# A change to a kernel

A Trainium2 kernel in raw Bass. Each change is traced through the code before it is run; then its result is given, and at the end why.

## The inputs

From the reference program:

~~~python
D_MODEL = 2048
BATCH = 1
SEQ = 512
DEPTH = 1
DEC_BATCH = 8
DEC_SEQ = 4
PAST_LEN = 4096
PAGE_SIZE = 128
HEAD_DIM = 64
ATT_WIDTH = D_MODEL // 4
ATT_HEADS = ATT_WIDTH // HEAD_DIM
ATT_KV_HEADS = ATT_HEADS // 4
ATT_GROUP = ATT_HEADS // ATT_KV_HEADS
ATT_KV_WIDTH = ATT_KV_HEADS * HEAD_DIM
WINDOW = 128
N_BUCKETS = 32
MAX_DISTANCE = 128
POOL_WIDTH = D_MODEL // 4
POOL_WINDOWS = (2, 4, 8, 16)
POOL_GROUPS = len(POOL_WINDOWS)
POOL_GROUP_DIM = POOL_WIDTH // POOL_GROUPS
POOL_BUF = max(POOL_WINDOWS) - 1
GLA_HEADS = 4
GLA_VALUE_WIDTH = D_MODEL // 2
GLA_KEY_WIDTH = GLA_VALUE_WIDTH // 2
GLA_DK = GLA_KEY_WIDTH // GLA_HEADS
GLA_DV = GLA_VALUE_WIDTH // GLA_HEADS
GLA_GATE_RANK = 16
GLA_GATE_TAU = 16.0
GLA_CHUNK = 32
MIX_WIDTH = ATT_WIDTH + POOL_WIDTH + GLA_VALUE_WIDTH
IN_SPLITS = (ATT_WIDTH, ATT_KV_WIDTH, ATT_KV_WIDTH, POOL_WIDTH,
             GLA_KEY_WIDTH, GLA_KEY_WIDTH, GLA_VALUE_WIDTH, GLA_VALUE_WIDTH)
N_MOD = 6
EPS = 1e-6
def setup_inputs(seed: int = 0) -> dict:
    key = jax.random.key(seed)
    ks = jax.random.split(key, 24)
    f32 = jnp.float32
    def nrm(k, shape, s=1.0):
        return jax.random.normal(k, shape, f32) * s
    lb = min(WINDOW, PAST_LEN)
    return {
        'x_prompt': nrm(ks[0], (BATCH, SEQ, D_MODEL)),
        'x_sample': nrm(ks[1], (DEC_BATCH, DEC_SEQ, D_MODEL)),
        'cache_win_k': nrm(ks[2], (DEPTH, DEC_BATCH, lb, ATT_KV_HEADS, HEAD_DIM)),
        'cache_win_v': nrm(ks[3], (DEPTH, DEC_BATCH, lb, ATT_KV_HEADS, HEAD_DIM)),
        'state_pool': nrm(ks[4], (DEPTH, DEC_BATCH, POOL_BUF, POOL_WIDTH)),
        'state_gla': nrm(ks[5], (DEPTH, DEC_BATCH, GLA_HEADS, GLA_DK, GLA_DV), 4.0),
        'c_prompt': nrm(ks[6], (BATCH, D_MODEL)),
        'c_sample': nrm(ks[7], (DEC_BATCH, D_MODEL)),
        'w_ada': nrm(ks[8], (DEPTH, D_MODEL, N_MOD * D_MODEL), 0.5 * D_MODEL ** -0.5),
        'b_ada': nrm(ks[9], (DEPTH, N_MOD * D_MODEL), 0.02),
        'g_mix': 1.0 + nrm(ks[10], (DEPTH, D_MODEL), 0.05),
        'g_ffn': 1.0 + nrm(ks[11], (DEPTH, D_MODEL), 0.05),
        'w_in': nrm(ks[12], (DEPTH, D_MODEL, IN_WIDTH), D_MODEL ** -0.5),
        'w_out': nrm(ks[13], (DEPTH, MIX_WIDTH, D_MODEL), MIX_WIDTH ** -0.5),
        'rel_bias': nrm(ks[14], (N_BUCKETS, ATT_HEADS), 0.5),
        'sinks': nrm(ks[15], (DEPTH, ATT_HEADS)),
        'w_pool': nrm(ks[16], (DEPTH, POOL_GROUPS, POOL_GROUP_DIM, POOL_GROUP_DIM), POOL_GROUP_DIM ** -0.5),
        'pool_scale': 1.0 + nrm(ks[17], (DEPTH, POOL_WIDTH), 0.1),
        'w_a2': nrm(ks[18], (DEPTH, GLA_GATE_RANK, GLA_KEY_WIDTH), GLA_GATE_RANK ** -0.5),
        'b_a2': nrm(ks[19], (DEPTH, GLA_KEY_WIDTH), 0.1),
        'g_gla': 1.0 + nrm(ks[20], (DEPTH, GLA_VALUE_WIDTH), 0.05),
        'w_gu': nrm(ks[21], (DEPTH, D_MODEL, 2 * D_FF), D_MODEL ** -0.5),
        'w_down': nrm(ks[22], (DEPTH, D_FF, D_MODEL), D_FF ** -0.5),
        'g_final': 1.0 + nrm(ks[23], (D_MODEL,), 0.05),
    }
def setup_inputs(seed=0):
    import zlib
    import numpy as np
    out = dict(_drawn_inputs(seed))
    spreads = {}
    factors = {'g_ffn': 4.081, 'rel_bias': 4.451, 'sinks': 23.727, 'pool_scale': 4.315, 'g_gla': 8.0}
    for name, (base, spread) in spreads.items():
        noise = np.random.default_rng([zlib.crc32(name.encode()), seed]).standard_normal(out[name].shape)
        drawn = base * np.exp(spread * noise) if base else spread * noise
        out[name] = __import__('jax').numpy.asarray(drawn.astype(out[name].dtype))
    for name, factor in factors.items():
        out[name] = (out[name] * factor).astype(out[name].dtype)
    return out
~~~

## The kernel

This version passes the check below. Parts that the changes do not touch are left out, as marked.

~~~python
from contextlib import ExitStack
import numpy as np
import concourse.bass as bass
from concourse import mybir
F32 = mybir.dt.float32
F32R = mybir.dt.float32r
I32 = mybir.dt.int32
ALU = mybir.AluOpType
ACT = mybir.ActivationFunctionType
AX_X = mybir.AxisListType.X
P = 128
D = 2048
KT = D // P
SEQ, DEC_B, DEC_T = 512, 8, 4
HPT, HST = SEQ // 2, DEC_B * DEC_T // 2
HT = HPT + HST
NT = 2 * HT
# ... lines 18 to 22 left out
CH = 32
# ... lines 24 to 26 left out
DFF = 5632
FT = DFF // P
FC = 4
NFC = FT // FC
EPS = 1e-6
NEG = -1e30
NSEQ = 1 + DEC_B * DEC_T
LO_AT = 32
HU = 1024
# ... lines 36 to 43 left out
V_OUT = V_HEAD + 4 * V_HEAD_STEP
V_FFN = V_OUT + 2 * KT
V_CHUNK = 2 * 2 * FC + KT * FC // 8
V_END = V_FFN + V_CHUNK * NFC
# ... lines 48 to 65 left out
A_FIRST, N_HB = 8, 2 * len(A_ROWS)
# ... lines 67 to 73 left out
DOWN = KT // 2
STEPS = FT + 3 * DOWN
OPS = 7
# ... lines 77 to 79 left out
OPENS = (True, True, False, True, False, False, True)
QUARTER = (0, 3, 1, 4, 2, 5, 6)
# ... lines 82 to 88 left out
    out, at = {}, 0
# ... lines 90 to 93 left out
PRM, PRM_N = offsets([("g_mix", KT), ("g_ffn", KT), ("g_final", KT), ("b_ada", 96),
                      ("sinks", 8), ("sinks_dec", 4), ("c", KT * 9)])
CST, CST_N = offsets([("ident", P), ("sel", NSEQ), ("chunk_reset", NT), ("chunk_mask", P), ("dec_mask", 32),
                      ("dec_rows", DEC_B), ("dec_cols", DEC_B * 32), ("pool_inv", 64), ("ones", P), ("eps", 1)])
HP_AT, HP_N = offsets([("w_pool", P), ("w_a2", P), ("b_a2", 1), ("g_gla", 2), ("pool_scale", 1)])
MSK, MSK_N = offsets([("keep", 256), ("neg", 256), ("keep_dec", 320), ("neg_dec", 320)])
class At:
    def __init__(self, base):
        self.base = base
    def __add__(self, k):
        return At(self.base + k)
    def val(self, plus=0):
        return self.base + plus
    def div(self, m, scale=1, plus=0):
        return self.base // m * scale + plus
    def mod(self, m):
        return self.base % m
# ... lines 111 to 124 stand in the diff
    with ExitStack() as ctx:
        program(nc, ctx, ins, outs)
def program(nc, ctx, ins, outs):
    base = (nc.sbuf_base + 31) // 32 * 32
    tile_b = NT * 4
    spot = [base]
    def sb(name, shape, dt=F32, at=None):
        n = int(np.prod(shape[1:])) * 4
        if at is None:
            at = spot[0]
            spot[0] = (at + n + 31) // 32 * 32
        return nc.alloc_sbuf_tensor_at(name, shape, dt, offset=at)
    PR = sb("PR", [P, PRM["c"][0]])
    SC = sb("SC", [P, 32])
    TB = sb("TB", [P, 1])
    mod_at = spot[0]
    MOD = sb("MOD", [P, 4 * KT, NSEQ])
    CS = sb("CS", [P, KT, CP])
    ADAR = sb("ADAR", [P, HB])
    SEL = sb("SEL", [P, NSEQ])
    NS = sb("NS", [P, 12])
    cn_at = spot[0]
    CN = sb("CN", [P, CST_N])
    hs_at = spot[0]
    HH = sb("HH", [P, KT, NT], F32R)
    HL = sb("HL", [P, KT, NT], F32R)
    mix_at = spot[0]
    MIX = sb("MIX", [P, KT, NT])
    raw_at = spot[0]
    RW = [sb(f"RW{i}", [P, HU]) for i in range(RAW)]
    WL = [sb(f"WL{i}", [P, HU], F32R, at=raw_at + 4 * HU * i) for i in range(RAW)]
    wh_at = spot[0]
    WH = [sb(f"WH{i}", [P, HU], F32R) for i in range(HIS)]
    ar_at = spot[0]
    AR = [sb(f"AR{i}", [P, HU]) for i in range(AS)]
    k_at = spot[0]
    KTT = sb("KTT", [P, NT])
    VTT = sb("VTT", [P, NT])
    VTK = sb("VTK", [P, NB + 1, P])
    GA = sb("GA", [P, NT])
    d_at = spot[0]
    QX0 = [sb(f"QX0{i}", [P, NT]) for i in range(4)]
    AC0 = sb("AC0", [P, NT])
    RN0 = sb("RN0", [P, NT])
    TM0 = [sb(f"TM0{i}", [P, NT]) for i in range(4)]
    ADA0 = sb("ADA0", [P, 512])
    CIN = sb("CIN", [P, KT * 9])
    end0 = spot[0]
    spot[0] = mix_at + 8 * tile_b
# ... lines 174 to 176 left out
    assert spot[0] <= mix_at + KT * tile_b
    spot[0] = d_at
# ... lines 179 to 191 left out
    mk_at = spot[0]
    MK = sb("MK", [P, MSK_N])
    attn_end = spot[0]
    spot[0] = k_at
    GQ = sb("GQ", [P, NT])
    GK = sb("GK", [P, NT])
    KDT = sb("KDT", [P, NB + 1, P])
    spot[0] = d_at
    v_at = spot[0]
    GV = [sb(f"GV{i}", [P, NT]) for i in range(2)]
    GG = [sb(f"GG{i}", [P, NT], at=v_at + i * tile_b) for i in range(2)]
    GVT = sb("GVT", [P, NB + 1, DV])
    gb_at = spot[0]
    GB = sb("GB", [P, NT])
    GT = sb("GT", [P, NT])
    OT = sb("OT", [P, NB, DV], at=gb_at)
    EB = sb("EB", [P, NT])
    en_at = spot[0]
    EN = sb("EN", [P, NT])
    ED = sb("ED", [P, NT])
# ... lines 212 to 215 left out
    SS = [sb(f"SS{i}", [P, DV]) for i in range(2)]
    SD = sb("SD", [P, DEC_B, DV])
    assert spot[0] >= mk_at
    ATT = sb("ATT", [P, NB, P])
    ATD = sb("ATD", [32, 32])
    HP = sb("HP", [P, HP_N])
    gla_end = spot[0]
    x1_at = (nc.sbuf_usable_end - KT * tile_b) // 32 * 32
    X1 = sb("X1", [P, KT, NT], at=x1_at)
    assert max(attn_end, gla_end, end0) <= nc.sbuf_usable_end, (attn_end, gla_end, end0, nc.sbuf_usable_end)
    half_b = HT * 4
    part_b = KT // 2 * half_b
    HS = sb("HS", [P, 7, 2, KT // 2, HT], F32R, at=hs_at)
    hs_end = hs_at + 14 * part_b
    spot[0] = hs_at + 10 * part_b
    QX = [sb(f"QX{i}", [P, NT]) for i in range(2)]
    AC = sb("AC", [P, NT])
    RN = sb("RN", [P, NT])
    QXF = [sb(f"QXF{i}", [P, NT], at=hs_at + i * part_b + 6 * half_b) for i in range(2)]
    ACF, RNF = (sb(n, [P, NT], at=hs_at + i * part_b + 6 * half_b) for n, i in (("ACF", 2), ("RNF", 3)))
    GR = [sb(f"GR{i}", [P, 4, HU], at=at) for i, at in enumerate((ar_at, wh_at))]
    dead_at = mod_at + 2 * KT * NSEQ * 4
    dead_end = cn_at + 4 * CST["ones"][0]
    WO = [[sb(f"WO{i}{part}", [P, HU], F32R, at=at) for part, at in enumerate(pair)]
          for i, pair in enumerate(((k_at, k_at + 4 * HU), (hs_end, dead_at + 8 * HU), (dead_at + 4 * HU, dead_at)))]
    W16, W167 = (sb(n, [P, HT], at=hs_end + 4 * HU + i * half_b) for i, n in enumerate(("W16", "W167")))
    W1, W5 = (sb(n, [P, HT], at=k_at + 8 * HU + i * half_b) for i, n in enumerate(("W1", "W5")))
    assert hs_end + 4 * HU + 2 * half_b <= wh_at and dead_at + 12 * HU <= dead_end
    assert k_at == ar_at + 16 * HU and k_at + 8 * HU + 2 * half_b <= x1_at
    X1_FREE = 3
    X1_BACK = (0, X1_FREE, X1_FREE + 1, 8, KT)
    spot[0] = x1_at + X1_FREE * tile_b
    AF = [sb("AF0", [P, NT])]
    SG = [sb(f"SG{i}", [P, HT]) for i in range(2)]
    AF += [sb(f"AF{i}", [P, NT]) for i in (1, 2)]
    TT = sb("TT", [P, 4, HT])
# ... lines 252 to 258 stand in the diff
        a, b = PRM[name]
        return PR[:, a:b]
    def cst(name):
        a, b = CST[name]
        return CN[:, a:b]
    ident, ones = cst("ident"), cst("ones")
    eps = cst("eps")
    def halves(ap):
        return ap.rearrange("p (a n) -> p a n", a=2)
    def pair(ap, stride, n):
        return bass.AP(ap.tensor, ap.offset, [ap.ap[0], [stride, 2], [1, n]], runtime_checks=ap.runtime_checks,
                       dep_tracking_offset=ap.dep_tracking_offset)
    def prompt(ap):
        return pair(ap, HPT + 2 * HST, HPT)
    def decode(ap):
# ... lines 274 to 280 left out
    names = (
# ... lines 282 to 284 left out
        "xsq acc sum_done rms rstd nrm nrm_aff nrm_dec h_hi h_lo "
# ... lines 286 to 296 left out
        "x1_tmp x1_done x1_acc x1_sq x1_out "
        "hs_hi hs_lo t1_made t2_made t3_made t4_made "
        "combined w_hi w_lo w_used copied c11_read gate_b sums taken "
        "t_made af_hi af_lo parts_out "
        "table fin y_out").split()
    S = {n: ctx.enter_context(nc.semaphore(n)) for n in names}
# ... lines 303 to 305 left out
    quarter_in = [ctx.enter_context(nc.semaphore(f"quarter_in{i}")) for i in range(7)]
# ... lines 307 to 311 left out
    def weight_part(s, at):
        x, n = GR[s % 2], slots(s)
        return x[:, at, :] if s < FT else x[:, 0:n, 256 * at:256 * at + 256]
    def operand(n):
        s = n // OPS
        return weight_part(s, (PLACE_UP if s < FT else PLACE_DOWN)[n % OPS])
    def split_part(n, part):
        s, x = n // OPS, WO[n % 3][part]
        return x[:, :] if s < FT else x[:, 0:256 * slots(s)].rearrange("p (s c) -> p s c", c=256)
    def raw_ready(e, n):
        s, i = n // OPS, n % OPS
# ... lines 323 to 329 left out
    def hs_piece(q, part, h):
        return HS[:, q, part, 4 * h:4 * h + 4, :]
# ... lines 332 to 335 left out
    def _(sp):
        lo, up = PRM["c"]
        sp.dma_start(CIN[:, :], ins["params"][:, lo:up]).then_inc(S["small_in"], 16)
        sp.dma_start(PR[:, :], ins["params"][:, 0:lo]).then_inc(S["small_in"], 16)
        sp.dma_start(CN[:, :], ins["consts"]).then_inc(S["small_in"], 16)
        lo, up = CST["sel"]
        for a in (0, 64):
            sp.dma_start(SEL[a:a + 64, :], ins["consts"][0:64, lo:up]).then_inc(S["small_in"], 16)
        def load(v):
            if v.base >= RAW:
                sp.wait_ge(S["used"], v.val(1 - RAW))
            sp.dma_start(RW[v.mod(RAW)][:, :], ins["weights"][row(v)]).then_inc(raw[v.mod(RAW)], 16)
        def load_ada(n):
            if n >= AS:
                sp.wait_ge(S["ada_used"], n - AS + 1)
            at = ada_in[n % AS]
            if n < ADA_V * A_FIRST:
                sp.dma_start(AR[n % AS][:, :], ins["weights"][n]).then_inc(at, 16)
                return
            x, s = divmod(n - ADA_V * A_FIRST, AS)
            r, c = A_ROWS[x // 2] + 2 * s, x % 2 * HB
            for w in range(2):
                sp.dma_start(AR[n % AS][:, 2 * HB * w:2 * HB * w + 2 * HB].rearrange("p (k n) -> p k n", k=2),
# ... lines 359 to 362 left out
        for n in range(ADA_V * A_FIRST):
            if n == AS:
                sp.dma_start(MIX[:, :, :], ins["xT"]).then_inc(S["x_in"], 16)
# ... lines 366 to 371 left out
        for t in range(T_OUT):
            if t >= T_W["q0"] and t % 2 == 0 and t != T_W["ga"]:
                x += 1
                if x < N_HB:
                    load_half(x)
            load(At(t + RAW))
        def load_group(s):
            if s == 0:
                sp.wait_ge(S["ada_used"], ADA_V * A_FIRST + AS * N_HB)
            elif s == 1:
                sp.wait_ge(S["used"], T_FFN)
            else:
                sp.wait_ge(S["w_lo"], OPS * (s - 1))
            for j, r in enumerate(rows_of(s)):
                sp.dma_start(GR[s % 2][:, j, :], ins["weights"][r]).then_inc(group_in[s % 2], 16)
# ... lines 387 to 393 stand in the diff
        load_group(0)
        load_group(1)
        for s in range(STEPS):
# ... lines 397 to 403 stand in the diff
            sp.wait_ge(S["fin"], k + 1)
            sp.dma_start(outs["yT"][:, k, :], X1[:, k, :]).then_inc(S["y_out"], 16)
        sp.wait_ge(S["y_out"], 16 * KT)
    @block.gpsimd
    def _(g):
        g.memset(CS[:, :, :], 0.0).then_inc(S["cs_zero"], 1)
        g.wait_ge(S["xsq"], 2)
        g.tensor_tensor(AC0[:, :], QX0[0][:, :], QX0[1][:, :], ALU.add).then_inc(S["acc"], 1)
        for k in range(2, KT):
            g.wait_ge(S["xsq"], k + 1)
            g.wait_ge(S["acc"], k - 1)
            g.tensor_tensor(AC0[:, :], AC0[:, :], QX0[k % 4][:, :], ALU.add).then_inc(S["acc"], 1)
        for k in range(KT):
            td = decode(TM0[k % 4][:, :])
            g.wait_ge(S["nrm"], k + 1)
# ... lines 419 to 421 left out
            g.tensor_tensor(td, decode(MIX[:, k, :]), MOD[:, KT + k, 1:NSEQ], ALU.mult).then_inc(S["nrm_dec"], 1)
            g.wait_ge(S["nrm_dec"], 2 * k + 1)
            g.tensor_tensor(td, td, MOD[:, k, 1:NSEQ], ALU.add).then_inc(S["nrm_dec"], 1)
# ... lines 425 to 435 left out
        def mask(name):
            lo, up = MSK[name]
            return MK[:, lo:up]
# ... lines 439 to 444 left out
        for kv in range(KVH):
            g.tensor_tensor(SBT[:, kv], SBT[:, kv], mask("neg_dec").rearrange("p (g n) -> p g n", g=2), ALU.add)\
                .then_inc(S["bias_done"], 1)
        g.tensor_tensor(BT[:, :, :], BT[:, :, :], mask("neg").unsqueeze(1).broadcast_to([P, 8, 256]), ALU.add)\
# ... lines 449 to 462 left out
        for q in range(4):
# ... lines 464 to 466 left out
            for i in range(q + 1):
# ... lines 468 to 470 left out
                g.tensor_tensor(WA[i % 2][:, lo:], cur[:, lo:], cur[:, lo - n:16 + SEQ - n], ALU.add)\
                    .then_inc(S["u_step"], 1)
                g.tensor_tensor(WE[i % 2][:, :, lo - 1:], cur_e[:, :, lo - 1:],
                                cur_e[:, :, lo - 1 - n:BUF + DEC_T - n], ALU.add).then_inc(S["u_step"], 1)
# ... lines 475 to 477 left out
            lo, up = CST["pool_inv"]
# ... lines 479 to 493 left out
        assert step == sum(U_STEPS)
        g.wait_ge(S["u_step"], step)
        for q in range(4):
            g.dma_start(outs["pool_dec"][:, q], UE[:, q, :, DEC_T:]).then_inc(S["ue_out"], 16)
        g.dma_start(outs["pool_prompt"], UO[:, :, :]).then_inc(S["ue_out"], 16)
        g.wait_ge(S["att_stored"], NB)
        g.wait_ge(S["kv_out"], 16 * 6)
        g.wait_ge(S["ue_out"], 80)
        g.memset(VR[:, :, :], 0.0).then_inc(S["gla_zero"], 1)
        for h in range(GH):
            if h:
                g.dma_start(HP[:, :], ins["head_params"][h]).then_inc(S["head_in"], 16)
            g.dma_start(SD[:, :, :], ins["gla_state"][h]).then_inc(S["state_in"], 16)
            g.wait_ge(S["state_up"], NCH * (h + 1))
            g.wait_ge(S["seq_up"], DEC_B * (h + 1))
            g.dma_start(outs["gla_prompt"][h], SS[0][:, :]).then_inc(S["s_out"], 16)
            g.dma_start(outs["gla_dec"][h], SD[:, :, :]).then_inc(S["state_out"], 16)
            g.wait_ge(S["s_out"], 16 * (h + 1))
            g.wait_ge(S["state_out"], 16 * (h + 1))
            g.wait_ge(S["mixed"], 2 * (h + 1))
        for k in range(0, KT, 4):
            g.dma_start(X1[:, k:k + 4, :], ins["xT"][:, k:k + 4, :]).then_inc(x1_in[k // 4], 16)
        def add_square(r, k, acc, sq):
            g.wait_ge(S["x1_sq"], r * KT + k + 1)
            g.wait_ge(S["x1_acc"], r * KT + k + 1)
            g.tensor_tensor(acc[:, :], acc[:, :], sq[k % 2][:, :], ALU.add).then_inc(S["x1_acc"], 1)
        g.wait_ge(S["h_lo"], 2 * KT)
        g.memset(AC[:, :], 0.0).then_inc(S["x1_acc"], 1)
        for k in range(KT - 1):
            add_square(0, k, AC, QX)
        g.wait_ge(S["mod_scaled"], 5)
        for b in range(2):
            td = X1[:, 8 * b:8 * b + 8, HPT:HPT + 2 * HST]
            g.wait_ge(S["nrm"], KT + 8 * b + 8)
# ... lines 528 to 561 stand in the diff
            a.wait_ge(raw[v.mod(RAW)], v.div(RAW, 16, 16))
            if v.base >= HIS:
                a.wait_ge(S["used"], v.val(1 - HIS))
            a.activation(WH[v.mod(HIS)][:, :], RW[v.mod(RAW)][:, :], ACT.Copy).then_inc(S["hi"], 1)
        def banks(m):
            return PJ[:, 2 * m.mod(2):2 * m.mod(2) + 2, 0:HT]
        def evacuate(m, v, dst, func=ACT.Copy):
            a.wait_ge(S["used"], v.val(1))
            a.activation(halves(dst), banks(m), func).then_inc(freed[m.mod(2)], 1)
        def rows(step, pair):
            halves_made = step - A_FIRST + 1
            a.wait_ge(S["ada_used"], ADA_V * (step + 1) if step < A_FIRST else ADA_V * A_FIRST + AS * halves_made)
            if step:
                a.wait_ge(S["ada_t"], step)
            if step < A_FIRST:
                a.activation(ADA0[:, :], PJ[:, 2 * pair, :], ACT.Copy).then_inc(S["ada_rows"], 1)
            else:
                a.activation(ADAR[:, :], PJ[:, 2 * pair, 0:HB], ACT.Copy).then_inc(S["ada_rows"], 1)
# ... lines 580 to 586 left out
        for b in range(A_FIRST):
            if b in (SQUARES_AT, SQUARES_AT + 1):
                for k in range(8 * (b - SQUARES_AT), 8 * (b - SQUARES_AT) + 8):
                    if k == 0:
                        a.wait_ge(S["x_in"], 16)
                    if k >= 4:
                        a.wait_ge(S["acc"], k - 4 if k > 4 else 1)
# ... lines 594 to 648 left out
        for q in range(4):
# ... lines 650 to 673 left out
            a.activation(UE[:, q, 0:4, BUF:], PJ[:, 2 * m.mod(2), HPT:HT].rearrange("p (b t) -> p b t", t=DEC_T),
                         ACT.Copy)
            a.activation(UE[:, q, 4:8, BUF:], PJ[:, 2 * m.mod(2) + 1, 0:HST].rearrange("p (b t) -> p b t", t=DEC_T),
# ... lines 677 to 744 left out
            head_rows("gg1")
            hi(v + (1 + LEAD))
            a.wait_ge(S["dec_out_mm"], h + 1)
            a.activation(OTD[:, :], PS[0:32, 3, 0:DV], ACT.Square, accum_out=VR[0:32, 0, NB:NB + 1])\
                .then_inc(S["out_sq"], 1)
            a.wait_ge(S["out_sq"], (NB + 1) * (h + 1))
            a.activation(VR[:, 1, :], VR[:, 0, :], ACT.Sqrt, bias=eps, scale=1.0 / DV).then_inc(S["norm_rms"], 1)
            a.wait_ge(S["norm_r"], h + 1)
            for b in range(NB // 2):
                a.activation(OT[:, b, :], o_block(b), ACT.Copy, scale=VR[:, 2, b:b + 1]).then_inc(S["out_scaled_a"], 1)
            a.activation(OTD[:, :], PS[0:32, 3, 0:DV], ACT.Copy, scale=VR[0:32, 2, NB:NB + 1])\
                .then_inc(S["out_scaled_a"], 1)
            evacuate(m, v + 1, GG[1][:, :], ACT.Silu)
        for k in range(KT):
            a.wait_ge(S["mixed"], 2 * GH - (KT - 1 - k if k >= KT - 2 else 2))
            a.activation(HH[:, k, :], MIX[:, k, :], ACT.Copy).then_inc(S["h_hi"], 1)
        def square_x1(r, k):
            a.wait_ge(S["x1_done"], KT + 32 * 2 + 2 * k + 2 if r else k + 1)
            a.wait_ge(S["x1_acc"], r * KT + max(k, 1))
            q = (QXF if r else QX)[k % 2]
            a.activation(q[:, :], X1[:, k, :], ACT.Square).then_inc(S["x1_sq"], 1)
            if not r:
                a.dma_start(XD[:, k, :], X1[:, k, :]).then_inc(S["x1_out"], 16)
        for k in range(KT):
            for t in (T_OUT + 2 * k + LEAD, T_OUT + 2 * k + 1 + LEAD):
                if t < T_FFN:
                    hi(At(t))
            if k:
                square_x1(0, k - 1)
        a.activation(TB[:, :], eps, ACT.Sqrt).then_inc(S["table"], 1)
        square_x1(0, KT - 1)
        def hi_op(n):
            raw_ready(a, n)
            a.wait_ge(S["w_used"], n - 2) if n >= 3 else a.wait_ge(S["used"], T_FFN)
            if n == 2:
                a.wait_ge(S["nrm_aff"], 2 * KT)
            a.activation(split_part(n, 0), operand(n), ACT.Copy).then_inc(S["w_hi"], 1)
        def slot(s, i):
            if i == 1:
                a.wait_ge(S["w_used"], OPS * s + 1)
                if s:
                    a.wait_ge(S["sums"], 5 * s - 2)
                a.activation(W1[:, :], (PJ, PS)[s % 2][:, 0, 0:HT], ACT.Copy).then_inc(S["copied"], 1)
            elif i == 2:
                a.wait_ge(S["w_used"], OPS * s + 2)
                if s:
                    a.wait_ge(S["taken"], 2 * s - 1)
                a.activation(W5[:, :], (PJ, PS)[s % 2][:, 1, 0:HT], ACT.Copy).then_inc(S["copied"], 1)
            elif i == 3 and s < FT:
                a.wait_ge(S["w_used"], OPS * s + 3)
# ... lines 795 to 798 left out
                a.activation(SG[0][:, :], (PJ, PS)[s % 2][:, 0, 0:HT], ACT.Silu).then_inc(S["c11_read"], 1)
            elif i == 6 and s < FT:
# ... lines 801 to 804 left out
            if OPS * s + i + 2 < OPS * STEPS:
                hi_op(OPS * s + i + 2)
        def parts_hi(p, n):
            if n == 0:
                a.wait_ge(S["taken"], 2 * (4 * (p // 2) + p % 2 + 3))
                if p:
                    a.wait_ge(S["parts_out"], 32 * p)
# ... lines 812 to 857 left out
        for s in range(1, STEPS):
            u = s - (STEPS - DOWN)
            for i in range(7):
                slot(s, i)
                if 3 <= s <= FT and s % 4 in (0, 3):
# ... lines 863 to 875 left out
        for w in range(2):
            a.wait_ge(S["sum_done"], 4 + w)
            a.activation(RNF[:, HT * w:HT * w + HT], PJ[:, w, 0:HT], ACT.Sqrt, bias=eps, scale=1.0 / D)\
                .then_inc(S["rms"], 1)
    @block.vector
    def _(d):
        def lo(v, n=HU):
# ... lines 883 to 885 left out
        def banks(m):
            return PJ[:, 2 * m.mod(2):2 * m.mod(2) + 2, 0:HT]
        def mod_part(step, pair):
            d.wait_ge(S["ada_t"], step + 1)
            n = 4 if step < A_FIRST else 2
            first = 4 * step if step < A_FIRST else 4 * A_FIRST + 2 * (step - A_FIRST)
            t, at = mod_tile(first), PRM["b_ada"][0] + first
            d.tensor_tensor(MOD[:, t:t + n, :], PJ[:, 2 * pair + 1, 0:n * NSEQ].rearrange("p (f s) -> p f s", f=n),
                            PR[:, at:at + n].unsqueeze(2).broadcast_to([P, n, NSEQ]), ALU.add).then_inc(S["mod_done"], 1)
        def scale_by(step, gain, first, n, k):
            d.wait_ge(S["mod_done"], step + 1)
            mod = MOD[:, first:first + n, :]
            d.scalar_tensor_tensor(out=mod, in0=mod, scalar=1.0,
                                   in1=prm(gain)[:, k:k + n].unsqueeze(2).broadcast_to([P, n, NSEQ]),
                                   op0=ALU.add, op1=ALU.mult).then_inc(S["mod_scaled"], 1)
        def nrm_x(k):
            d.tensor_tensor(MIX[:, k, :], MIX[:, k, :], RN0[:, :], ALU.mult).then_inc(S["nrm"], 1)
        def h_aff(k):
# ... lines 904 to 907 left out
            d.tensor_scalar(prompt(TM0[k % 4][:, :]), prompt(MIX[:, k, :]), MOD[:, KT + k, 0:1], MOD[:, k, 0:1],
                            ALU.mult, ALU.add).then_inc(S["nrm_aff"], 1)
# ... lines 910 to 914 left out
        d.tensor_scalar(NS[:, :], PR[:, PRM["sinks"][0]:PRM["sinks_dec"][1]], -1.0, None, ALU.mult)\
# ... lines 916 to 942 left out
        for n, name in enumerate(W_TILES[2:]):
            m, v = At(M_W[name]), At(T_W[name])
            lo(v + LEAD)
            if name == "ga":
# ... lines 947 to 953 left out
                for kv in range(KVH):
                    d.wait_ge(S["dec_scores"], kv + 1)
                    d.scalar_tensor_tensor(out=LS[:, kv].rearrange("p g n -> p (g n)"), in0=PS[:, kv, 0:320],
                                           scalar=HD ** -0.5, in1=SBT[:, kv].rearrange("p g n -> p (g n)"),
                                           op0=ALU.mult, op1=ALU.add).then_inc(S["dec_logits"], 1)
# ... lines 959 to 969 left out
                d.tensor_tensor(STD[:, 20:24], STD[:, 8:12], STD[:, 16:20], ALU.add).then_inc(S["dec_recip"], 1)
# ... lines 971 to 984 left out
        def normalise(job, k0):
# ... lines 986 to 988 left out
            d.tensor_tensor(st[:, 10:12], st[:, 4:6], st[:, 6:8], ALU.add).then_inc(S["att_recip"], 1)
# ... lines 990 to 996 left out
        for q in range(4):
            k0 = 1 if q == 0 else 0
            for n in range(4):
# ... lines 1000 to 1005 left out
                d.scalar_tensor_tensor(out=lg, in0=PS[:, n % 2, :].rearrange("p (j k) -> p j k", j=2)[:, :, 128 * k0:],
                                       scalar=HD ** -0.5, in1=BT[:, head:head + 2, 128 * k0:],
                                       op0=ALU.mult, op1=ALU.add).then_inc(S["att_logits"], 1)
# ... lines 1009 to 1042 left out
        for h in range(GH):
            def head_mod(name):
                mod_part(hb_in_head(h, name), (at(h, name)[0] + 1).mod(2))
            def update(c):
                last = pcol(c, CH) + CH - 1
# ... lines 1048 to 1054 left out
                d.scalar_tensor_tensor(out=SS[(c + 1) % 2][:, :], in0=SS[c % 2][:, :], scalar=EB[:, last:last + 1],
                                       in1=PS[:, 2 + c % 2, 0:DV], op0=ALU.mult, op1=ALU.add)\
# ... lines 1057 to 1066 left out
            d.tensor_scalar(halves(GB[:, :]), PS[:, 0:2, 0:HT], HP[:, HP_AT["b_a2"][0]:HP_AT["b_a2"][1]], None,
                            ALU.add).then_inc(S["gate_x"], 1)
# ... lines 1069 to 1075 left out
            d.tensor_tensor_scan(GT[:, :], cst("chunk_reset"), GB[:, :], 0.0, ALU.mult, ALU.add)\
# ... lines 1077 to 1135 left out
            for b in range(DEC_B):
# ... lines 1137 to 1140 left out
                last = scol(b) + DEC_T - 1
                d.wait_ge(S["seq_mm"], DEC_B * h + b + 1)
                d.scalar_tensor_tensor(out=SD[:, b, :], in0=SD[:, b, :], scalar=EB[:, last:last + 1],
                                       in1=PS[:, 2, 0:DV], op0=ALU.mult, op1=ALU.add)\
# ... lines 1145 to 1158 left out
        def residual(m, k):
# ... lines 1160 to 1163 left out
            d.tensor_tensor(SC[:, :].rearrange("p (a n) -> p a n", a=2), bank_decode(banks(m)),
                            MOD[:, gate, 1:NSEQ].rearrange("p (a n) -> p a n", a=2), ALU.mult).then_inc(S["x1_tmp"], 1)
            d.scalar_tensor_tensor(out=prompt(tile), in0=bank_prompt(banks(m)), scalar=MOD[:, gate, 0:1],
                                   in1=prompt(tile), op0=ALU.mult, op1=ALU.add).then_inc(freed[m.mod(2)], 1)
            d.wait_ge(S["x1_tmp"], k + 1)
            d.tensor_tensor(decode(tile), decode(tile), SC[:, :], ALU.add).then_inc(S["x1_done"], 1)
# ... lines 1170 to 1183 left out
        def lo_op(n):
            d.wait_ge(S["w_hi"], n + 1)
            if n == 2:
                d.wait_ge(S["nrm_dec"], 2 * KT + 4)
            d.tensor_tensor(split_part(n, 1), operand(n), split_part(n, 0).bitcast(F32), ALU.subtract)\
                .then_inc(S["w_lo"], 1)
        def combine(s, n):
            a11, a21, a12, a22 = (weight_part(s, x) for x in ((0, 1, 2, 3) if s < FT else (0, 2, 1, 3)))
            if n == 0:
                d.wait_ge(group_in[s % 2], groups_in(s))
                d.tensor_tensor(a21, a21, a22, ALU.add).then_inc(S["combined"], 1)
            elif n == 1:
                d.wait_ge(S["combined"], 4 * s + 1)
                d.wait_ge(S["w_lo"], OPS * s + 1)
                d.tensor_tensor(a11, a21, a11, ALU.subtract).then_inc(S["combined"], 1)
            elif n == 2:
                d.wait_ge(S["combined"], 4 * s + 2)
                d.wait_ge(S["w_lo"], OPS * s + 3)
                d.tensor_tensor(a12, a12, a11, ALU.subtract).then_inc(S["combined"], 1)
            else:
                d.wait_ge(S["w_lo"], OPS * s + 2)
                d.tensor_tensor(a21, a22, a11, ALU.subtract).then_inc(S["combined"], 1)
        def add_part(src, dst, out):
            d.tensor_tensor(out[:, :], dst[:, :], src, ALU.add).then_inc(S["sums"], 1)
        def into_x1(s, n, src, row, a):
            t = 2 * ((s - FT) % DOWN) + row
            done = KT + 4 * (s - FT) + n
            x = X1[:, t, HT * a:HT * a + HT]
            dec, pro = (slice(0, HST), slice(HST, HT)) if a else (slice(HPT, HT), slice(0, HPT))
            if s < FT + DOWN:
                d.wait_ge(x1_in[sum(t >= x for x in X1_BACK[1:-1])], 32)
            d.wait_ge(S["x1_done"], done)
            tmp = KT + 4 * (s - FT) + n
            d.tensor_tensor(SC[:, 0:HST], src[:, dec], MOD[:, KT + t, 1 + HST * a:1 + HST * a + HST], ALU.mult)\
                .then_inc(S["x1_tmp"], 1)
            mm = d.scalar_tensor_tensor(out=x[:, pro], in0=src[:, pro], scalar=MOD[:, KT + t, 0:1], in1=x[:, pro],
                                        op0=ALU.mult, op1=ALU.add)
# ... lines 1221 to 1225 left out
            d.tensor_tensor(x[:, dec], x[:, dec], SC[:, 0:HST], ALU.add).then_inc(S["x1_done"], 1)
        def tail(s):
            d.wait_ge(S["w_used"], OPS * s + 7)
            d.wait_ge(S["sums"], 5 * s + 4)
            add_part((PJ, PS)[s % 2][:, 3, 0:HT], W167, W167)
            d.wait_ge(S["sums"], 5 * s + 5)
            if s < FT:
# ... lines 1233 to 1236 left out
        def slot(s, i):
            x = (PJ, PS)[s % 2]
            if i == 0 and s:
                tail(s - 1)
            elif i == 3 and s >= FT:
                d.wait_ge(S["w_used"], OPS * s + 3)
                into_x1(s, 0, x[:, 0, 0:HT], 0, 0)
            elif i == 4:
                d.wait_ge(S["w_used"], OPS * s + 4)
                d.wait_ge(S["copied"], 2 * s + 1)
                add_part(x[:, 2, 0:HT], W1, W16)
            elif i == 5:
                d.wait_ge(S["w_used"], OPS * s + 5)
                d.wait_ge(S["sums"], 5 * s + 1)
                add_part(x[:, 1, 0:HT], W16, W16)
                if s >= FT:
                    d.wait_ge(S["sums"], 5 * s + 2)
                    into_x1(s, 1, W16[:, :], 0, 1)
            elif i == 6:
                d.wait_ge(S["w_used"], OPS * s + 6)
                add_part(x[:, 2, 0:HT], W1, W167)
                d.wait_ge(S["copied"], 2 * s + 2)
                d.wait_ge(S["sums"], 5 * s + 3)
                add_part(W167[:, :], W5, W5)
                d.wait_ge(S["sums"], 5 * s + 4)
                if s < FT:
                    d.wait_ge(S["gate_b"], s + 1)
# ... lines 1264 to 1275 stand in the diff
            t1, t2, t3, t4 = (TT[:, x, :] for x in range(4))
            if n == 0:
                d.wait_ge(S["taken"], 2 * (4 * (p // 2) + p % 2 + 3))
                d.tensor_tensor(t1, b12, b11, ALU.subtract).then_inc(S["t_made"], 1)
                d.tensor_tensor(t3, b22, b12, ALU.subtract).then_inc(S["t_made"], 1)
                d.wait_ge(S["t_made"], 4 * p + 2)
                d.tensor_tensor(t2, b22, t1, ALU.subtract).then_inc(S["t_made"], 1)
            elif n == 1:
                d.wait_ge(S["t_made"], 4 * p + 3)
                d.tensor_tensor(t4, b21, t2, ALU.subtract).then_inc(S["t_made"], 1)
            elif n == 2:
                for x, src, lo_q, up_q in ((1, AF[p % 2][:, 0:HT].unsqueeze(1), 0, 1), (2, halves(AF[2][:, :]), 1, 3)):
                    d.wait_ge(S["af_hi"], 3 * p + x)
                    d.tensor_tensor(SQ[:, 1, lo_q:up_q, :], src, SQ[:, 0, lo_q:up_q, :].bitcast(F32), ALU.subtract)\
                        .then_inc(S["af_lo"], 1)
            else:
                d.wait_ge(S["af_hi"], 3 * p + 3)
                d.tensor_tensor(SQ[:, 1, 3:7, :], TT[:, :, :], SQ[:, 0, 3:7, :].bitcast(F32), ALU.subtract)\
                    .then_inc(S["af_lo"], 1)
# ... lines 1295 to 1310 left out
        lo_op(0)
# ... lines 1312 to 1319 left out
        lo_op(1)
# ... lines 1321 to 1338 left out
        for s in range(1, STEPS):
            for i in range(7):
                slot(s, i)
                if 3 <= s <= FT and s % 4 in (0, 3) and 1 <= i <= 4:
                    turn_parts(2 * ((s - 3) // 4) + (s - 3) % 4, i - 1)
        tail(STEPS - 1)
        for w in range(2):
            d.wait_ge(S["rms"], 4 + w)
            d.reciprocal(RNF[:, HT * w:HT * w + HT], RNF[:, HT * w:HT * w + HT]).then_inc(S["rstd"], 1)
        d.wait_ge(S["rstd"], 6)
        g = PRM["g_final"][0]
        for k in range(KT):
            d.scalar_tensor_tensor(out=X1[:, k, :], in0=X1[:, k, :], scalar=PR[:, g + k:g + k + 1], in1=RNF[:, :],
                                   op0=ALU.mult, op1=ALU.mult).then_inc(S["fin"], 1)
    @block.tensor
    def _(e):
# ... lines 1355 to 1357 left out
        def ada_block(b, pair):
            if b >= 2:
                e.wait_ge(S["ada_rows"], b - 1)
            for s in range(ADA_V):
                n = ADA_V * b + s
                ada_slot(n)
                for c in range(2):
                    k = 2 * s + c
                    j = CP * (k % 4)
                    mm = e.matmul(PJ[j:j + CP, 2 * pair, :], CS[:, k, :], AR[n % AS][:, 512 * c:512 * c + 512],
                                  start=(k < 4), stop=(k >= KT - 4))
                mm.then_inc(S["ada_used"], 1)
        def ada_half(step, pair):
            for s in range(AS):
                n = ADA_V * A_FIRST + AS * (step - A_FIRST) + s
                ada_slot(n)
                for x in range(4):
                    mm = e.matmul(PJ[CP * x:CP * x + CP, 2 * pair, 0:HB], CS[:, 4 * s + x, :],
                                  AR[n % AS][:, HB * x:HB * x + HB], start=(s == 0), stop=(s == AS - 1))
                mm.then_inc(S["ada_used"], 1)
        def turn_rows(step, pair):
# ... lines 1379 to 1382 left out
            for f in range(n):
                mm = e.matmul(PJ[:, 2 * pair + 1, NSEQ * f:NSEQ * f + NSEQ], made[:, P * f:P * f + P],
# ... lines 1385 to 1397 left out
        def sum_squares(bank, *parts):
            for w in range(2):
                for n, x in enumerate(parts):
                    mm = e.matmul(bank[:, w, 0:HT], ones, x[:, HT * w:HT * w + HT], start=(n == 0),
                                  stop=(n == len(parts) - 1))
                if w or len(parts) > 1:
                    mm.then_inc(S["sum_done"], 1)
        def accumulate(m, v, k):
            out = [PJ[:, 2 * m.mod(2) + w, 0:HT] for w in range(2)]
# ... lines 1407 to 1437 left out
        def sum_x():
            e.wait_ge(S["acc"], KT - 1)
            sum_squares(PS, AC0)
# ... lines 1441 to 1547 left out
        for h in range(GH):
            def gates():
# ... lines 1550 to 1552 left out
                lo, up = HP_AT["w_a2"]
                for w in range(2):
                    mm = e.matmul(PS[:, w, 0:HT], HP[0:RANK, lo:up], GA[0:RANK, HT * w:HT * w + HT],
                                  start=True, stop=True)
                mm.then_inc(S["gate_mm"], 1)
            def pool_group():
                e.wait_ge(S["att_stored"], NB)
                e.wait_ge(S["u_step"], sum(U_STEPS[:h + 1]))
                lo, up = HP_AT["w_pool"]
                for w in range(2):
                    mm = e.matmul(PS[:, 2 + w, 0:HT], HP[:, lo:up], MIX[:, 4 + h, HT * w:HT * w + HT],
# ... lines 1564 to 1642 left out
            project(At(M_OUT + k), At(T_OUT + 2 * k))
        e.wait_ge(S["x1_acc"], KT)
        e.wait_ge(S["x1_sq"], KT)
        sum_squares(PS, AC, QX[1])
        def product(s, i):
            out = (PJ, PS)[s % 2][:, BANK[i], 0:HT]
            if s == 0 and i == 0:
                e.wait_ge(S["x1_done"], KT)
            if s == 1 and i == 0:
                e.wait_ge(S["rms"], 3)
            if s >= 2 and i == 0:
                e.wait_ge(S["c11_read"], s - 1)
            if s >= 2 and i in (1, 3, 6):
                e.wait_ge(S["sums"], 5 * (s - 2) + {1: 2, 3: 3, 6: 5}[i])
            if i in (2, 4):
# ... lines 1658 to 1665 stand in the diff
                if s == 0 and k % 4 == 0:
# ... lines 1667 to 1673 stand in the diff
            for i in range(7):
                product(s, i)
        e.wait_ge(S["x1_acc"], 2 * KT)
        e.wait_ge(S["x1_sq"], 2 * KT)
        sum_squares(PJ, ACF, QXF[1])
def t5_buckets():
    n = np.arange(WIN)
    nf = np.maximum(n, 16).astype(np.float32)
    large = 16 + (np.log(nf / np.float32(16)) / np.float32(np.log(8.0)) * 16).astype(np.int32)
    return np.where(n < 16, n, np.minimum(large, 31))
def by_feature(prompt_rows, decode_rows):
    x = np.concatenate([prompt_rows[0:HPT], decode_rows, prompt_rows[HPT:]], 0)
    return np.ascontiguousarray(x.reshape(NT, -1, P).transpose(2, 1, 0))
def by_token(x):
    x = x.transpose(2, 1, 0).reshape(NT, -1)
    return np.concatenate([x[0:HPT], x[HPT + 2 * HST:]], 0), x[HPT:HPT + 2 * HST]
def vectors(*xs):
    return np.concatenate([np.asarray(x).reshape(-1, P).T for x in xs], 1)
def weight_stream(w_ada, w_in, w_out, w_gu, w_down):
    out = np.zeros((V_ALL, P, HU), np.float32)
    def tiles(v, w):
        n = w.shape[1] // P
        x = w.reshape(2, 8, P, n, P).transpose(3, 0, 2, 1, 4)
        out[v:v + 2 * n] = x.reshape(2 * n, P, HU)
    def pairs(v, w):
        n = w.shape[1] // (2 * P)
        x = w.reshape(2, 8, P, n, 2, P).transpose(3, 0, 4, 2, 1, 5)
        out[v:v + 4 * n] = x.reshape(4 * n, P, HU)
    def ada(v, w):
        n = w.shape[1] // 512
        out[v:v + 8 * n] = w.reshape(8, 2, P, n, 512).transpose(3, 0, 2, 1, 4).reshape(8 * n, P, HU)
# ... lines 1705 to 1709 left out
    at = np.cumsum([0, 512, 128, 128, 512, 512, 512, 1024, 1024, RANK])
# ... lines 1711 to 1726 left out
    for c in range(NFC):
        v = V_FFN + V_CHUNK * c
        for f in range(FC):
            n = P * (FC * c + f)
            pairs(v + 4 * f, np.concatenate([w_gu[:, n:n + P], w_gu[:, DFF + n:DFF + n + P]], 1))
        w = w_down[P * FC * c:P * FC * (c + 1)].reshape(FC, P, KT // 2, 2, P)
        out[v + 4 * FC:v + V_CHUNK] = w.transpose(2, 1, 3, 0, 4).reshape(KT // 2, P, HU)
    return out
def constants():
# ... lines 1736 to 1741 left out
    sel = np.zeros((64, NSEQ), np.float32)
# ... lines 1743 to 1747 left out
    reset = np.ones((P, NT), np.float32)
# ... lines 1749 to 1788 left out
def kernel(x_prompt, x_sample, cache_win_k, cache_win_v, state_pool, state_gla, c_prompt, c_sample,
           w_ada, b_ada, g_mix, g_ffn, w_in, w_out, rel_bias, sinks, w_pool, pool_scale,
# ... lines 1791 to 1797 left out
    params = np.concatenate([vectors(g_mix[0], g_ffn[0], g_final, b_ada[0]), np.tile(sinks[0][None], (P, 1)),
# ... lines 1799 to 1817 left out
    shapes = {
        "yT": (P, KT, NT), "kv_prompt": (2, P, WIN), "kv_dec": (2, P, DEC_B * DEC_T), "k_past": (P, DEC_B, WIN - DEC_T),
# ... lines 1820 to 1823 left out
    ins = {n: nc.dram_tensor(f"in_{n}", x.shape, F32, kind="ExternalInput").ap() for n, x in arrays.items()}
    outs = {n: nc.dram_tensor(f"out_{n}", s, F32, kind="ExternalOutput").ap() for n, s in shapes.items()}
# ... lines 1826 to 1838 left out
~~~

## The check

Each version is built for the chip and then run in the instruction-level simulator with its race detector on. The run must end, and the outputs must be finite and agree with the reference within bounds. A version can fail by a data race, a semaphore race, a deadlock, NaN or inf, wrong values, a read of memory that it has not written, or a refusal by the build. The simulator fills memory that was never written with NaN and refuses most reads of bytes that still belong to an earlier tile.

## Change 1, to the kernel above

~~~diff
--- before.py
+++ after.py
@@ -111,14 +111,21 @@
 def mod_tile(t):
     t %= 4 * KT
     return t + KT if 2 * KT <= t < 3 * KT else t - KT if t >= 3 * KT else t
+def chunks(s):
+    if s < FT:
+        return 0, FC
+    r, t = divmod(s - FT, DOWN)
+    j, odd = t // 2, t % 2
+    return ((j, j + 3 + odd), (j + 3 + odd, j + 7 + odd), (j + 7 + odd, j + 11))[r]
 def slots(s):
-    return 4 if s < FT else min(4, NFC - 4 * ((s - FT) // DOWN))
-def group(s):
-    return (s - FT) // DOWN
+    lo, up = chunks(s)
+    return up - lo
+def last_use(v):
+    return max(s for s in range(FT, STEPS) if chunks(s)[0] <= v < chunks(s)[1])
 def rows_of(s):
     if s < FT:
         return [V_FFN + V_CHUNK * (s // FC) + 4 * (s % FC) + j for j in range(4)]
-    return [V_FFN + V_CHUNK * (4 * group(s) + j) + 4 * FC + (s - FT) % DOWN for j in range(slots(s))]
+    return [V_FFN + V_CHUNK * (v % NFC) + 4 * FC + (s - FT) % DOWN for v in range(*chunks(s))]
 def groups_in(s):
     return 16 * sum(slots(x) for x in range(s % 2, s + 1, 2))
 def build(nc, ins, outs):
@@ -252,7 +259,7 @@
     SQ = sb("SQ", [P, 2, 7, HT], F32R)
     assert spot[0] <= nc.sbuf_usable_end
     XD = nc.dram_tensor("x1_kept", (P, KT, NT), F32).ap()
-    XQ = nc.dram_tensor("act_parts", (3, 7, P, 2, KT // 2, HT), F32).ap()
+    XQ = nc.dram_tensor("act_parts", (7, P, 2, 2 * NFC, HT), F32).ap()
     PJ = ctx.enter_context(nc.psum_tensor("PJ", [P, 4, 512], F32))
     PS = ctx.enter_context(nc.psum_tensor("PS", [P, 4, 512], F32))
     def prm(name):
@@ -387,7 +394,7 @@
         def store_parts(c, j):
             sp.wait_ge(S["af_lo"], 3 * (2 * c + j) + 3)
             for part in range(2):
-                sp.dma_start(XQ[c // 4, :, :, part, 2 * (c % 4) + j, :].rearrange("q p n -> p q n"),
+                sp.dma_start(XQ[:, :, part, 2 * c + j, :].rearrange("q p n -> p q n"),
                              SQ[:, part, :, :].bitcast(F32)).then_inc(S["parts_out"], 16)
         for t in range(T_OUT + RAW, T_FFN):
             load(At(t))
@@ -397,7 +404,7 @@
             if 3 <= s <= FT and s % 4 in (0, 3):
                 store_parts((s - 3) // 4, (s - 3) % 4)
             if s + 2 < STEPS:
-                if s >= FT - 1 and (s + 1 - FT) % DOWN == 0:
+                if s == FT - 1:
                     sp.wait_ge(S["w_used"], OPS * (s + 1))
                 load_group(s + 2)
         for k in range(KT):
@@ -528,34 +535,46 @@
             g.tensor_tensor(td, td, MOD[:, 8 * b:8 * b + 8, 1:NSEQ], ALU.mult).then_inc(S["nrm_dec"], 1)
             g.wait_ge(S["nrm_dec"], 2 * KT + 2 * b + 1)
             g.tensor_tensor(td, td, MOD[:, 2 * KT + 8 * b:2 * KT + 8 * b + 8, 1:NSEQ], ALU.add).then_inc(S["nrm_dec"], 1)
-        def load_quarter(s, i):
-            g0, n = group(s + 1), 2 * slots(s + 1)
+        def load_parts(s, i, v, n):
             if i == 0:
-                g.wait_ge(S["parts_out"], 64 * min(4 * g0 + 4, NFC))
+                g.wait_ge(S["parts_out"], 64 * min(v + n, NFC))
+            if v:
+                g.wait_ge(quarter_in[i], 16 * max(v - 2, 1))
             g.wait_ge(S["w_used"], OPS * s + i + 1)
-            g.dma_start(HS[:, QUARTER[i], :, 0:n, :].bitcast(F32), XQ[g0, QUARTER[i], :, :, 0:n, :])\
+            at, c = 2 * (v % 4), 2 * (v % NFC)
+            g.dma_start(HS[:, QUARTER[i], :, at:at + 2 * n, :].bitcast(F32), XQ[QUARTER[i], :, :, c:c + 2 * n, :])\
                 .then_inc(quarter_in[i], 16)
         def load_x1(n):
             lo, up = X1_BACK[n:n + 2]
             g.dma_start(X1[:, lo:up, :], XD[:, lo:up, :]).then_inc(x1_in[n], 16)
-        for s in (FT - 1, FT + DOWN - 1, FT + 2 * DOWN - 1):
-            if s == FT - 1:
-                g.wait_ge(S["w_used"], OPS * (s - 1))
-                load_x1(0)
+        g.wait_ge(S["w_used"], OPS * (FT - 2))
+        load_x1(0)
+        for i in range(OPS):
+            load_parts(FT - 1, i, 0, 3)
+            if i == 5:
+                g.wait_ge(S["af_lo"], 3 * (2 * NFC - 1))
+                load_x1(1)
+        for i in range(OPS):
+            load_parts(FT - 1, i, 3, 1)
+        g.wait_ge(S["parts_out"], 64 * NFC)
+        for v in range(4, 3 + NFC):
+            if v in (4, 5):
+                g.wait_ge(S["w_used"], OPS * (FT + v - 4) + 5)
+                load_x1(v - 2)
+            if last_use(v - 4) >= STEPS - DOWN:
+                break
             for i in range(OPS):
-                load_quarter(s, i)
-                if s == FT - 1 and i == 5:
-                    g.wait_ge(S["af_lo"], 3 * (2 * NFC - 1))
-                    load_x1(1)
-            if s == FT - 1:
-                g.wait_ge(S["parts_out"], 64 * NFC)
-                for n in range(2, 4):
-                    g.wait_ge(S["w_used"], OPS * (FT + n - 2) + 5)
-                    load_x1(n)
+                load_parts(last_use(v - 4), i, v, 1)
         g.wait_ge(S["w_used"], OPS * (STEPS - DOWN))
         g.memset(ACF[:, :], 0.0).then_inc(S["x1_acc"], 1)
-        for k in range(KT - 1):
-            add_square(1, k, ACF, QXF)
+        for u in range(DOWN):
+            if u:
+                add_square(1, 2 * u - 1, ACF, QXF)
+            for v in range(11, 14):
+                if last_use(v - 4) == STEPS - DOWN + u:
+                    for i in range(OPS):
+                        load_parts(STEPS - DOWN + u, i, v, 1)
+            add_square(1, 2 * u, ACF, QXF)
     @block.scalar
     def _(a):
         def hi(v):
@@ -1264,12 +1283,12 @@
                     d.tensor_tensor(af_tile(s)[:, HT:NT], SG[1][:, :], W5[:, :], ALU.mult).then_inc(S["taken"], 1)
                 else:
                     into_x1(s, 2, W5[:, :], 1, 1)
-            if OPS * s + i + 2 < OPS * STEPS:
-                lo_op(OPS * s + i + 2)
             if i < 3:
                 combine(s, i + 1)
             elif i == 5 and s + 1 < STEPS:
                 combine(s + 1, 0)
+            if OPS * s + i + 2 < OPS * STEPS:
+                lo_op(OPS * s + i + 2)
         def turn_parts(p, n):
             b11, b12 = (AF[p % 2][:, HT * a:HT * a + HT] for a in range(2))
             b21, b22 = (AF[2][:, HT * a:HT * a + HT] for a in range(2))
@@ -1658,8 +1677,9 @@
                 e.wait_ge(S["copied"], 2 * s + i // 2)
             if i == 5:
                 e.wait_ge(S["sums"], 5 * s + 1)
-            if s >= FT and (s - FT) % DOWN == 0:
-                e.wait_ge(quarter_in[i], 16 * (group(s) + 1))
+            first, last = chunks(s)
+            if s == FT or s > FT and last > chunks(s - 1)[1]:
+                e.wait_ge(quarter_in[i], 16 * (last - 2))
             n, tiles = OPS * s + i, 2 * slots(s)
             e.wait_ge(S["w_lo"], n + 1)
             for k in range(tiles):
@@ -1667,7 +1687,7 @@
                     e.wait_ge(S["hs_lo"], 2 * MADE.index(QUARTER[i]) + k // 4 + 1)
                 w = [WO[n % 3][part][:, P * k:P * k + P] for part in range(2)]
                 for x, (part, y) in enumerate(((0, 0), (0, 1), (1, 0))):
-                    mm = e.matmul(out, w[part], HS[:, QUARTER[i], y, k, :], start=OPENS[i] and k == 0 and x == 0,
+                    mm = e.matmul(out, w[part], HS[:, QUARTER[i], y, (2 * first + k) % (KT // 2), :], start=OPENS[i] and k == 0 and x == 0,
                                   stop=k == tiles - 1 and x == 2, skip_group_check=True)
             mm.then_inc(S["w_used"], 1)
         for s in range(STEPS):
~~~

### Trace

1. The hunks, in the diff's order.
   - `chunks`, `slots`, `last_use`, `rows_of`: which down-projection chunks each step s ≥ FT takes, and the `GR` rows loaded. `group` goes.
   - `XQ` becomes (7, P, 2, 22, HT) in DRAM.
   - `store_parts`: writes `XQ[:, :, part, 2*c+j, :]`, semaphore `parts_out`.
   - SP loop: the `w_used` wait stays only at s == FT-1.
   - gpsimd: `load_quarter` becomes `load_parts`, writing `HS` k-positions 2*(v%4) onward, semaphore `quarter_in[i]`; the `X1` loads and the final `add_square` loop are rearranged.
   - vector `slot`: `combine` now comes before `lo_op`.
   - tensor `product`: `quarter_in` wait and `HS` index change.

2. Constants: FT = 5632/128 = 44, NFC = 11, KT = 16, DOWN = 8, STEPS = 68, OPS = 7, HT = 272, NT = 544.
   `chunks` by hand:
   - s=44 (0,3), 45 (0,4), 46 (1,4), 47 (1,5), ..., 51 (3,7).
   - s=52 (3,7), 53 (4,8), ..., 58 (6,10), 59 (7,11).
   - s=60 (7,11), 61 (8,11), 62 (8,12), 63 (9,12), 64 (9,13), 65 (10,13), 66 (10,14), 67 (11,14).

   Does each output pair see all 11 chunks once? For t=0: 0..2, 3..6, 7..10. For t=2: 1..3, 4..7, 8..11, where 11 % 11 = 0. For t=7: 3..6, 7..10, 11..13, which is 0..2 modulo 11. Each covers 11 chunks, so the sum is complete.

3. Do weights and activations pair up? `rows_of` takes `v % NFC` in order, so slot c of `GR` is v = first + c, and `split_part` gives it k = 2c, 2c+1. `HS[..., (2*first + k) % 8, :]` is position 2*(v%4) + k%2. `load_parts` writes `at = 2 * (v % 4)` from `c = 2 * (v % NFC)`. Each range spans at most 4 values of v, so residues do not collide. Within one step the pairing holds.

4. Counts on `quarter_in[i]`. The first load (v=0, n=3) brings 16, v=3 brings 32, and v in general 16*(v-1). The PE waits `16 * (last - 2)`: s=44 for 16, s=45 for 32, s=47 (last 5) for 48, s=62 (last 12) for 160, s=66 (last 14) for 192. Each is the count of v = last-1. The loader waits `16 * max(v - 2, 1)`, so one load per semaphore is in flight. The Trainium skill's DMA page warns that two DMAs sharing a semaphore can fill each other's count; this wait prevents it.

5. Does each load wait for the previous tenant of its slot? `last_use(0..9)` = 45, 47, 49, 52, 54, 56, 58, 60, 62, 64. v=4 goes in after op i of step 45 and is first used at 47; v=7 after 52, used at 53; v=11 after 60, used at 62; v=13 after 64, used at 66. `w_used >= OPS*s+i+1` covers op i, the only reader of `QUARTER[i]`. Against the `HS` matmuls this is ordered.

6. DRAM side: `parts_out` rises 32 per (c, j), 64 per chunk, and the scalar engine's `a.wait_ge(S["parts_out"], 32 * p)` keeps each store pair behind the previous one. Waiting 192 before v=0..2, 256 before v=3 and 704 before v=4 is exact. Closed.

7. `load_x1(2)` and `load_x1(3)` still follow `parts_out` 704 and the same `w_used` values. `load_x1(3)` now queues behind the v=4 loads of step 45, and X1 tile 8 is first needed at step 48. No cycle appears.

8. `combine` before `lo_op`: combine 2 at i=1 needs `w_lo` 7s+3, whose `lo_op(7s+2)` is issued at i=0; combine 3 at i=2 needs only 7s+2. No deadlock from these waits. `PLACE_UP`, `PLACE_DOWN` and most of `raw_ready` are left out, so which operand each combine may overwrite cannot be fully confirmed.

9. What else lives in `HS`? The unchanged lines place `QXF` at `hs_at + i * part_b + 6 * half_b` for i = 0, 1, and `ACF`, `RNF` the same way with i = 2, 3. `HS` is [P, 7, 2, 8, HT], so `part_b` = 8 * `half_b` is one (quarter, part) block. Each [P, NT] overlay is 2 * `half_b`, exactly k = 6, 7 of blocks (0,0), (0,1), (1,0), (1,1). `ACF` is therefore `HS[:, 1, 0, 6:8, :]`. Before the change, the last round took 3 slots, k = 0..5, and left 6 and 7 free. Is that still so?

10. It is not. At s=60, `chunks` is (7, 11), so first = 7 and (14 + k) % 8 for k = 0, 1 gives 6 and 7. Op i=2 has `QUARTER[2]` = 1, so product(60, 2) reads `HS[:, 1, 0, 6:8, :]` with y = 0. On gpsimd, `g.wait_ge(S["w_used"], OPS * (STEPS - DOWN))` is 420, reached when step 59 ends, and then `g.memset(ACF[:, :], 0.0)` writes the same bytes.
    Does anything order the memset against product(60, 2), which raises `w_used` to 423? The memset asks only for 420. The PE at step 60 has no new `quarter_in` wait, since last stays 11, and the printed product waits (`sums`, `copied`, `w_lo`, `c11_read`) concern weights and banks, none of them this memset. Nothing orders the two.

11. The same position suffers further. v=11 has v%4 = 3, so `load_parts(60, i, 11, 1)` writes k = 6, 7 of all seven quarters, and steps 62 to 67 read them. For i=0 that DMA lands on both `QXF` tiles, which the scalar engine writes from `square_x1(1, 0)` on, gated by `x1_done` and `x1_acc`, not by `quarter_in[0]`. For i=2 it lands on `ACF` after the zeroing, and `add_square(1, ...)` then adds into it without waiting for `quarter_in[2]`. Steps 62 to 67 read squares as activations, and the final norm sums activations. Values would be wrong too.

12. Ranking. The counts, chunk cover and slot reuse are consistent. The fault is that k = 6, 7 of the first two quarters are live in the last round while `ACF` and `QXF` occupy them. The earliest collision is the `ACF` memset against the matmul reads of step 60, unordered on every schedule; the DMA-against-`QXF` conflict follows. Wrong values would come later, but the race detector meets the unordered accesses first. The forecast is a data race in SBUF.

Verdict before the run: it fails with a data race (chance of passing: 3 in 100).

### Result

The version read memory that it had not written, or went out of bounds.

~~~text
RuntimeError: Attempt to read data for sbuf tensor HS_145 (id: 102) accessed memory that's potentially conflicting with
  - ACF_152 (line 143, 
~~~

## Trying a fix

Step 10 found it: the message's HS_145 is the tensor read, and ACF_152 the overlay on its k = 6, 7; the rest is cut. A repair can rehouse ACF and QXF, since step 11 shows both hit: GR[1]'s unused fourth slot and dead MOD bytes, sharing one QXF buffer.

~~~diff
--- before.py
+++ after.py
@@ -142,7 +142,7 @@
             spot[0] = (at + n + 31) // 32 * 32
         return nc.alloc_sbuf_tensor_at(name, shape, dt, offset=at)
-    PR = sb("PR", [P, PRM["c"][0]])
     SC = sb("SC", [P, 32])
     TB = sb("TB", [P, 1])
+    PR = sb("PR", [P, PRM["c"][0]])
     mod_at = spot[0]
     MOD = sb("MOD", [P, 4 * KT, NSEQ])
@@ -239,6 +239,7 @@
     AC = sb("AC", [P, NT])
     RN = sb("RN", [P, NT])
-    QXF = [sb(f"QXF{i}", [P, NT], at=hs_at + i * part_b + 6 * half_b) for i in range(2)]
-    ACF, RNF = (sb(n, [P, NT], at=hs_at + i * part_b + 6 * half_b) for n, i in (("ACF", 2), ("RNF", 3)))
+    QXF = [sb("QXF", [P, NT], at=mod_at + 4 * KT * NSEQ - tile_b)] * 2
+    ACF = sb("ACF", [P, NT], at=wh_at + 12 * HU)
+    RNF = sb("RNF", [P, NT], at=hs_at + 3 * part_b + 6 * half_b)
     GR = [sb(f"GR{i}", [P, 4, HU], at=at) for i, at in enumerate((ar_at, wh_at))]
     dead_at = mod_at + 2 * KT * NSEQ * 4
@@ -780,5 +781,5 @@
         def square_x1(r, k):
             a.wait_ge(S["x1_done"], KT + 32 * 2 + 2 * k + 2 if r else k + 1)
-            a.wait_ge(S["x1_acc"], r * KT + max(k, 1))
+            a.wait_ge(S["x1_acc"], KT + k + 1 if r else max(k, 1))
             q = (QXF if r else QX)[k % 2]
             a.activation(q[:, :], X1[:, k, :], ACT.Square).then_inc(S["x1_sq"], 1)
~~~

Steps 61, 63, 65 and 67 take three slots, so ACF is clear of GR[1]'s operands after w_used 420. QXF covers MOD tiles 0 to 15 and the 64 bytes before them, where PR now keeps only the sinks. Waiting for KT + k + 1 makes one square buffer enough, and RNF is written after the last product. The left-out readers of the sinks and the placement of the squares are the risk, yet passing is likelier than not. Chance of passing: 77 in 100.

The patched version passed the check.

The run confirms the new homes and the single buffer only together; no hunk was tried alone, and the patched version was not run on a chip. It cures the fault: `ACF` and `QXF` no longer lie in `HS`, and `RNF`, which stays there, is written only after the last product. It gives up an overlap: square k of the last round now waits for the add of square k - 1. That no later line reads the sinks or needs MOD tiles 0 to 15 was in part a guess at left-out lines.

## Why change 1 failed

The check's rule decides: it refuses most reads of bytes that still belong to an earlier tile, and the matmul's read of `HS` is one that it refused. Before the change the last round had `min(4, NFC - 4 * 2)` = 3 slots, so k ran over 0 to 5 and the overlaid positions were free. The wait for `w_used` 420 put the memset after the reads of step 59; against the products of the last round that slot count alone, and no semaphore, protected the overlay.

A chip would be harmed too (not run): if the memset lands first, its zeros replace live activations, and the Trainium skill's overview page calls unsynchronised access to the same memory a real hazard.

The trace in hindsight. Steps 9 and 10 found the cause. Step 12 chose the wrong class: "the race detector meets the unordered accesses first". That assumed, without checking, that the order question is decided before ownership of the bytes. The memset is let go two products ahead of product(60, 2), so it can land first, and a later read under the name `HS` then meets bytes last written under another name. The message shows that refusal.

Step 12's "on every schedule" speaks of the missing order, and does not settle which check reports.

The second fault of step 11, the v = 11 loads landing on the squares and their sum, is not what the first run reported. The patched version does not have it, because those tiles left `HS`. The chunk, `quarter_in` and `last_use` numbers hold when recounted.

To carry over. When a change alters which part of a buffer is live while an overlay on it is in use, recheck every tile overlaid on the part that used to be free. If a write under the overlay's name can precede a read under the old name, weigh the simulator's ownership refusal as well as a race.
